# A change to a kernel

A Trainium2 kernel in raw Bass. Each change is traced through the code before it is run; then its result is given, and at the end why.

## The inputs

From the reference program:

~~~python
D_MODEL = 1024
BATCH = 1
SEQ = 256
DEPTH = 2
N_NSA_HEADS = 8
N_NSA_KV = 2
NSA_GROUP = N_NSA_HEADS // N_NSA_KV
N_SB_HEADS = 4
N_FOX_HEADS = 4
HEAD_DIM = D_MODEL // (N_NSA_HEADS + N_SB_HEADS + N_FOX_HEADS)
MIX_WIDTH = (N_NSA_HEADS + N_SB_HEADS + N_FOX_HEADS) * HEAD_DIM
ROPE_DIM = HEAD_DIM // 4
ROPE_THETA = 500000.0
CMP_BLOCK = 32
CMP_STRIDE = 16
CMP_HIDDEN = HEAD_DIM
SEL_BLOCK = 64
SEL_TOPK = 16
WINDOW = 512
Q_BLOCK = 128
SEL_Q_BLOCK = 32
MEM_LEN = 256
N_MEM_HEADS = 4
MEM_HEAD_DIM = 64
D_FF = 2816
CONV_WIDTH = 3
EPS = 1e-6
NSA_Q = N_NSA_HEADS * HEAD_DIM
NSA_KV = N_NSA_KV * HEAD_DIM
NSA_GATES = 3 * N_NSA_HEADS
SB_W = N_SB_HEADS * HEAD_DIM
FOX_W = N_FOX_HEADS * HEAD_DIM
IN_COLS = NSA_Q + 6 * NSA_KV + NSA_GATES + 3 * SB_W + 3 * FOX_W + N_FOX_HEADS
GRID_W = 64
CTX_LEN = 256
N_MIXERS = 2
RET_HEADS = 4
RET_QK_DIM = D_MODEL // RET_HEADS
RET_V_DIM = 2 * D_MODEL // RET_HEADS
RET_CHUNK = 128
DECAY_EXP_FWD = 5.0
DECAY_EXP_BWD = 5.5
def setup_inputs(seed=0):
    out = dict(first_inputs(seed))
    for name, value in second_inputs(seed + 1).items():
        if name != "x":
            out[name + "_2"] = value
    return out
def setup_inputs(seed=0):
    import zlib
    import numpy as np
    out = dict(_drawn_inputs(seed))
    spreads = {}
    factors = {'norm_mix': 3.144,
     'b_forget': 3.522,
     'cmp_pe_k': 8.0,
     'norm_cross': 8.0,
     'norm_mem': 8.0,
     'conv_b': 4.748,
     'norm_mix_2': 3.9,
     'norm_ffn_2': 6.535,
     'final_norm_2': 2.715}
    for name, (base, spread) in spreads.items():
        noise = np.random.default_rng([zlib.crc32(name.encode()), seed]).standard_normal(out[name].shape)
        drawn = base * np.exp(spread * noise) if base else spread * noise
        out[name] = __import__('jax').numpy.asarray(drawn.astype(out[name].dtype))
    for name, factor in factors.items():
        out[name] = (out[name] * factor).astype(out[name].dtype)
    return out
~~~

## The kernel

This version passes the check below. Parts that the changes do not touch are left out, as marked.

~~~python
import numpy as np
from contextlib import ExitStack
import concourse.bass as bass
from concourse import mybir
S = 256
D = 1024
KB = D // 128
DEPTH = 2
DH = 64
D_FF = 2816
FB = D_FF // 128
NC_BLK = 16
N_CMP = 15
CMP_L = 32
# ... lines 15 to 21 left out
FIRST = ["qkv", "mkv", "out", "mq", "mo", "up", "down"]
# ... lines 23 to 33 left out
def stage_table():
# ... lines 35 to 43 left out
    assert j == DEPTH * N_MOD
# ... lines 45 to 62 left out
V_CW = _take(DEPTH * 2 * FB * 3)
V_CB = _take(DEPTH * 2 * FB)
V_BF = _take(DEPTH * 4)
V_PE = _take(DEPTH * 2 * CMP_L)
# ... lines 67 to 87 left out
def constants():
    c = np.zeros((128, NCONST), np.float32)
    p = np.arange(128)[:, None]
    f = np.arange(128)[None, :]
# ... lines 92 to 98 left out
    for qt in range(2):
        n = np.arange(NC_BLK)[None, :]
        ok = (n < N_CMP) & (16 * n + CMP_L - 1 <= qt * 128 + p)
        c[:, C_CMP + qt * NC_BLK:C_CMP + (qt + 1) * NC_BLK] = np.where(ok, 0, NEG)
    for j in range(4):
        for g in range(2):
            c[:, C_BM + 2 * j + g] = (np.arange(128) // NC_BLK == g * 4 + j) & (np.arange(128) % NC_BLK < N_CMP)
    c[:, C_SUM4:C_SUM4 + 2 * NC_BLK] = p % (2 * NC_BLK) == np.arange(2 * NC_BLK)[None, :]
    c[:, C_SUMG:C_SUMG + 28] = p % 32 == np.arange(28)[None, :]
    c[:, C_EPS] = EPS
    return c
def rope_first():
# ... lines 111 to 117 stand in the diff
    inv = 10000.0 ** (-np.arange(64, dtype=np.float64) / 64)
    t = np.arange(S)
    out = np.zeros((128, 4, S))
    for half, pos in enumerate((t // 64, t % 64)):
        ang = inv[:, None] * pos[None, :]
        out[:, half] = np.concatenate([np.cos(ang)] * 2)
        out[:, 2 + half] = np.concatenate([-np.sin(ang), np.sin(ang)])
    return np.ascontiguousarray(out.reshape(128, -1).astype(np.float32))
def decays():
    out = np.zeros((RET_HEADS, 128, 4, S))
    i = np.arange(S)[None, :]
    j = np.arange(S)[:, None]
    for h in range(RET_HEADS):
# ... lines 131 to 133 left out
        out[h] = np.concatenate([own, ctx]).reshape(4, 128, S).transpose(1, 0, 2)
# ... lines 135 to 149 left out
def transformer(nc, xT_d, memT_d, ctxT_d, cond_d, stream_d, vecs_d, const_d, rope1_d, rope2_d, decay_d,
# ... lines 151 to 154 left out
    with ctx:
# ... lines 156 to 160 left out
        WH = sb("WH", [128, 2, PIECE], F32R)
# ... lines 162 to 175 left out
        still = sb("still", [128, 512], BF16)
# ... lines 177 to 187 left out
        w2 = sb("w2", [64, 2, DH])
        csum = sb("csum", [128, 2, DH])
# ... lines 190 to 202 left out
        mod = sb("mod", [128, DEPTH * 48])
# ... lines 204 to 208 left out
        def at(name, shape, kb, dt=F32):
            return nc.alloc_sbuf_tensor_at(name, shape, dt, offset=arena_at + kb * 1024)
        P = at("P", [128, 22, S], 0)
        memT = at("memT", [128, KB, S], 48)
        Vt = at("Vt", [128, 12, 128], 22)
        W1k = at("W1k", [128, CMP_L, DH], 28)
        W1v = at("W1v", [128, CMP_L, DH], 36)
        rows_k = at("rows_k", [128, CMP_L, 2 * NC_BLK], 44)
# ... lines 217 to 224 left out
        swapped = [at("swapped0", [128, 2, S], 66), mq]
# ... lines 226 to 230 left out
        Q2 = at("Q2", [128, 8, S], 0)
# ... lines 232 to 245 left out
        projs = ctx.enter_context(nc.psum_tensor("projs", [128, 2, 512], F32))
        acc = [accs[:, i, :] for i in range(4)]
        proj = [projs[:, i, :] for i in range(2)]
# ... lines 249 to 256 left out
        in_rope1, in_rope2, in_gw, in_w1v, in_w1k, in_w2 = (
            sem(n) for n in ("in_rope1", "in_rope2", "in_gw", "in_w1v", "in_w1k", "in_w2"))
# ... lines 259 to 264 left out
        bank_free = [sem("bank_free0"), sem("bank_free1")]
# ... lines 266 to 272 left out
        in_swap = [sem("in_swap0"), sem("in_swap1")]
# ... lines 274 to 322 left out
        def loop(eng, steps, step, chain=None, per=0, peel=0):
# ... lines 324 to 334 left out
        def _(sp):
# ... lines 336 to 350 left out
            sp.dma_start(rope1[:], rope1_d).then_inc(in_rope1, 16)
# ... lines 352 to 371 left out
        def _(act):
# ... lines 373 to 375 left out
            def split(r, s):
                act.wait_ge(loaded, r + 1)
                A(WH[:, s, :], ring[:, r % RING, :], ACT.Copy).then_inc(wh_ready, 1)
# ... lines 379 to 381 left out
            def split_both(r):
                act.wait_ge(loaded, r + 1)
                A(WH[:, 0, :], ring[:, r % RING, :], ACT.Copy).then_inc(wh_ready, 2)
            def weights(k, evac=None, per=0, peel=0, before=None, tail=None, after=None, evac_first=False, banks=True, late=None, raw=None):
                st = TABLE[k]
                def step(i, last):
                    if last and raw:
                        split_ahead(TABLE[k + 1]["r0"] + 1)
                        act.wait_ge(mm_done, i * 2 + (st["p0"] + 1))
                        split_both(TABLE[k + 1]["r0"])
                        raw()
                        return
                    if late and is_first(i):
                        late()
                    if late and is_first(i) and not last:
                        for s in range(2):
                            act.wait_ge(mm_done, st["p0"] + s + 1)
                            split(next_piece(st, i, s), s)
                        if evac:
                            evac(0, 0)
                        return
                    for s in range(2):
                        if last and s == 1 and tail:
                            tail()
                        act.wait_ge(mm_done, i * 2 + (st["p0"] + s + 1))
                        if before:
                            before(i, s)
                        if evac and evac_first:
                            evac(i, s)
                        if not last:
                            split(next_piece(st, i, s), s)
                        elif k + 1 < len(TABLE):
                            split(TABLE[k + 1]["r0"] + s, s)
                        if late and evac and s == 0 and type(i) is int and i == 1:
                            evac(0, 1)
                            continue
                        if late and evac and s == 1 and type(i) is int and i == 1:
                            evac(1, 0)
                        if evac and not evac_first:
                            evac(i, s)
                if after:
                    for i in range(st["steps"]):
                        step(i, i + 1 == st["steps"])
                        after(i)
                else:
                    loop(act, st["steps"], step, chain, per, peel)
                if evac and banks:
                    n["q"] += st["steps"]
            def upper(step, count):
                act.wait_ge(prod_ready, count)
                A(FH[:, step, :], prod[:], ACT.Copy).then_inc(fh_ready, 1)
            def copy_to(dst, scale=1.0):
                def evac(i, s):
                    A(dst(i * 2 + s), proj[s][:, 0:S], ACT.Copy, scale=scale).then_inc(bank_free[s], 1)
                return evac
            def square(src, m, kb):
                if kb >= 4:
                    act.wait_ge(sq_used, 8 * m + kb - 3)
                A(scr1[:, kb % 4, :], src[:, kb, :], ACT.Square).then_inc(sq_ready, 1)
# ... lines 441 to 451 left out
            def raw_high(gain, kb, sel):
                A(AH[:, kb, sel, :], x[:, kb, :], ACT.Copy, scale=gain[:, kb:kb + 1]).then_inc(nh_ready, 1)
            def raw_squares():
# ... lines 455 to 458 left out
                A(rms[:], misc[:, 0:S], ACT.Copy).then_inc(sum_ready, 1)
                n["norm"] += 1
                n["split"] += 1
            def raw_root():
# ... lines 463 to 465 left out
            def raw_norm(k, gain, sel, blocks, shift=None, ready=None, after=None):
                def begin():
# ... lines 468 to 471 left out
                    for kb in range(KB):
                        act.wait_ge(x_ready, n["x"] + kb // blocks + 1)
# ... lines 474 to 481 left out
            def norm(src, shift=None, sel=0, final=False, squared=False, ahead=None, between=None):
                if not squared:
                    for kb in range(KB):
                        square(src, n["norm"], kb)
# ... lines 486 to 501 left out
            def attend(units):
# ... lines 503 to 523 left out
                def turned_copy(v):
# ... lines 525 to 531 left out
                    else:
                        A(PT[:, u % 2, :, 0:w], turned_of(u, un)[:, :, 0:w], ACT.Copy).then_inc(pt_ready, 1)
                def out_block(v):
                    act.wait_ge(pv_done, u0 + v + 1)
                    A(AH[:, units[v]["b"], 0, :], ob[n["o"] % 2][:, 0:S], ACT.Copy).then_inc(oh_ready, 1)
# ... lines 537 to 547 left out
            for i in range(DEPTH):
                k0 = i * len(FIRST)
                if i == 0:
# ... lines 551 to 560 left out
                    A(WX[:], ring[:, 1, :], ACT.Copy).then_inc(wh_ready, 1)
                    act.wait_ge(in_ones, 16)
                    raw_squares()
                def memory_kv(step, s):
                    A((mq if step == 0 else mk)[:, s, :], proj[s][:, 0:S], ACT.Copy).then_inc(bank_free[s], 1)
                def turned_out(t, dst, bank):
                    act.wait_ge(turn_mm, 4 * i + t + 1)
                    A(dst, bank.rearrange("p (a n) -> p a n", a=4), ACT.Copy).then_inc(turned, 1)
                def memory_high(*blocks):
                    for kb in blocks:
                        high(n["scaled"], kb, sel=1)
                def swap(part, step, b0, nb):
                    for s in range(2):
                        act.wait_ge(bank_free[s], n["q"] + step + 2)
                    if i or part > 1:
# ... lines 576 to 593 stand in the diff
                        act.dma_start(w2[:], w2_d[i]).then_inc(in_w2, 16)
                        act.dma_start(W1v[:], w1_d[i, 1]).then_inc(in_w1v, 16)
                        act.dma_start(W1k[:], w1_d[i, 0]).then_inc(in_w1k, 16)
# ... lines 597 to 604 left out
                    if step == 4 and i == 0:
                        act.wait_ge(in_const, 16)
                        A(identb[:], ident, ACT.Copy)
                        A(mqkb[:], const[:, C_MQK:C_MQK + 128], ACT.Copy)
                        A(mkqb[:], const[:, C_MKQ:C_MKQ + 128], ACT.Copy)
                    if step == 5:
# ... lines 611 to 613 left out
                        A(csum[:], accs[:, 0:2, 0:DH], ACT.Copy).then_inc(part_ready, 1)
# ... lines 615 to 625 left out
                    if step == 7:
# ... lines 627 to 632 left out
                        A(kcmp[:, 0:NC_BLK], acc[1][:, 0:NC_BLK], ACT.Copy).then_inc(kc_ready, 1)
# ... lines 634 to 636 left out
                    if step == 8:
                        act.wait_ge(st_mm, i + 1)
                        A(sT[:], accs[:, 2:4, 0:S], ACT.Copy).then_inc(st_ready, 1)
                        turned_out(1, Vt[:, 4:8, :], ob[0])
                        memory_high(6, 7)
                    if step == 9:
                        act.wait_ge(cc_mm, i + 1)
                        A(CC[:], ob[0][:, 0:S], ACT.Copy).then_inc(cc_ready, 1)
# ... lines 645 to 647 left out
                    if step == 11:
                        act.wait_ge(pct_mm, i + 1)
                        A(PcT[:], acc[1][:, 0:S], ACT.Copy).then_inc(pct_ready, 1)
# ... lines 651 to 657 stand in the diff
                weights(k0 + 1, memory_kv, after=lambda step: aside(MIX + step))
                if i == DEPTH - 1:
                    act.wait_ge(nl_ready, 8 * n["split"])
                    act.dma_start(ctxT[:], ctxT_d).then_inc(in_ctx, 16)
                attend(units_first())
                raw_norm(k0 + 2, vecs[:, V_CROSS + i * KB:V_CROSS + (i + 1) * KB], 1, 2)
                weights(k0 + 3, late=raw_root)
                n["q"] += 1
                attend(units_memory())
                if i == DEPTH - 1:
# ... lines 668 to 670 left out
                raw_norm(k0 + 4, vecs[:, V_FFN + i * KB:V_FFN + (i + 1) * KB], 1, 2)
                def up(step, s):
# ... lines 673 to 676 left out
                    w2 = vecs[:, bass.ds(V_CW + i * 2 * FB * 3 + 2 * 2 * FB + j, 1)]
                    cb = vecs[:, bass.ds(V_CB + i * 2 * FB + j, 1)]
                    act.wait_ge(bank_free[s], step + (n["q"] + 2))
                    if s == 0 and not is_first(step):
                        act.wait_ge(prod_ready, step + n["pair"])
                    A(cv[:, s, :], us[:, s, :], ACT.Identity, bias=cb, scale=w2).then_inc(tap_ready, 1)
# ... lines 683 to 689 left out
                weights(k0 + 5, up, peel=2, late=raw_root)
# ... lines 691 to 693 left out
                if i == 0:
                    raw_norm(k0 + 6, vecs[:, V_MIX + KB:V_MIX + 2 * KB], 0, 2)
                else:
                    weights(k0 + 6, tail=squares(2))
                    n["x"] += 4
            K = DEPTH * len(FIRST)
            def second_ffn(k, layer):
                def swiglu(step, s):
                    if s == 0:
                        if is_first(step):
                            act.preload_act_table(ACT.Silu)
                        act.wait_ge(bank_free[0], step + (n["q"] + 2))
# ... lines 706 to 708 left out
                weights(k, swiglu, peel=2, late=raw_root)
# ... lines 710 to 712 left out
                else:
                    weights(k + 1, tail=squares(1))
# ... lines 715 to 734 left out
            def swap(rot, steps):
                what, h = (Q2, K2)[rot // 4], rot % 4
                for s in range(2):
                    act.wait_ge(bank_free[s], n["q"] + steps + 1)
                act.wait_ge(swap_used, 4 * DEPTH + rot - 1)
# ... lines 740 to 747 stand in the diff
                        square(ctxT, n["norm"], kb)
                if step == 3:
                    root()
# ... lines 751 to 759 stand in the diff
            n["scaled"] += 1
            def keys(i, s):
                A(K2[:, i * 2 + s, :], proj[s][:], ACT.Copy, scale=256 ** -0.5).then_inc(bank_free[s], 1)
            weights(K + 2, keys, after=lambda step: swap(4 + step, step + 1))
# ... lines 764 to 767 left out
            def ret_root(h):
                act.wait_ge(ret_ms, h + 1)
                A(rms[:], proj[0][:, 0:S], ACT.Sqrt, bias=eps, scale=1.0 / 512).then_inc(ret_rms, 1)
            def ret_high(h):
                act.wait_ge(ret_t, h + 1)
                A(GH[:, 4 * h:4 * h + 4, :], G2[:, 4 * h:4 * h + 4, :], ACT.Copy).then_inc(ret_h, 1)
            def values(i, s):
                h, part = divmod(2 * i + s, 4)
                if part == 3:
                    for t in range(2):
                        A(V2[:, h % 2, t, :], acc[t], ACT.Copy).then_inc(ret_v, 1)
            def heads(i, s):
# ... lines 780 to 789 left out
            weights(K + 3, heads, before=values, after=lambda step: None, banks=False)
# ... lines 791 to 795 left out
            raw_norm(K + 4, gs[:, 1, :], 0, 1, shift=mod_of(0, 3), after=last_head)
            second_ffn(K + 5, 0)
            def conv_in(i, s):
                if s == 0:
                    act.wait_ge(bank_free[0], i + (n["q"] + 2))
                    A(cv[:, 0, :], cv[:, 0, :], ACT.Identity, bias=cvs[:, 0, S:S + 1]).then_inc(silu_ready, 1)
                else:
                    act.wait_ge(prod_ready, i + (n["pair"] + 1))
                    A(CV[:, i, :], CU[:, i, 1:S + 1], ACT.Copy, scale=vecs[:, bass.ds(i + (V_CW2 + KB), 1)]).then_inc(tap_ready, 1)
            weights(K + 7, conv_in, peel=2, late=raw_root)
            n["pair"] += KB
            def conv_upper(i, s):
                act.wait_ge(prod_ready, i * 2 + (n["pair"] + s + 1))
                A(FH[:, i * 2 + s, :], prod[:], ACT.Copy).then_inc(fh_ready, 1)
            weights(K + 8, conv_upper)
            n["pair"] += KB
            raw_norm(K + 9, gs[:, 3, :], 0, 1, shift=mod_of(1, 3))
            second_ffn(K + 10, 1)
            norm(x, squared=True, final=True)
        @block.vector
        def _(dve):
# ... lines 817 to 825 left out
            def bank(step, s):
                return acc[2 + s] if type(step) is int and step == 1 else proj[s]
# ... lines 828 to 850 left out
            def weights(k, evac=None, per=0, peel=False, before=None, gate=None, into_x=False, after=None, raw=None, ahead=None, late=None):
# ... lines 852 to 940 left out
            def scaled(m, src, gain, kb, by):
                if kb >= 4:
                    dve.wait_ge(nl_ready, 8 * m + kb - 3)
                V.scalar_tensor_tensor(out=scr2[:, kb % 4, :], in0=src[:, kb, :], scalar=gain[:, kb:kb + 1], in1=by[:],
# ... lines 945 to 963 left out
            def norm(src, gain, sel=0, shift=None, final=None):
                root()
                m = n["split"]
                for kb in range(KB):
                    if final:
                        V.scalar_tensor_tensor(out=final[0][:, kb, :], in0=src[:, kb, :], scalar=gain[:, kb:kb + 1], in1=rstd[:],
                                               op0=ALU.mult, op1=ALU.mult).then_inc(final[1], 1)
                        continue
                    scaled(m, src, gain, kb, rstd)
# ... lines 973 to 1030 left out
            dve.sem_inc(bank_free[0], 1)
            dve.sem_inc(bank_free[1], 1)
            for i in range(DEPTH):
                k0 = i * len(FIRST)
                if i == 0:
                    dve.wait_ge(in_gain, 16)
                    dve.wait_ge(in_x, 16)
                    dve.wait_ge(in_x2, 16)
                    raw_lows(vecs[:, V_MIX:V_MIX + KB], 0)
                    split(0, 0, 0)
# ... lines 1041 to 1047 stand in the diff
                def turned_by(part, b0, nb):
                    dve.wait_ge(cos_done, 4 * i + part + 1)
                    V.tensor_tensor(P[:, b0:b0 + nb, :], P[:, b0:b0 + nb, :], cv[:, 0:nb, :], ALU.add).then_inc(rope_done, 1)
                    dve.wait_ge(rope_done, 4 * i + part + 1)
                def memory_scaled(*blocks):
                    for kb in blocks:
                        scaled(n["split"], memT, gain_m, kb, rstd_m)
                def memory_low(*blocks):
# ... lines 1056 to 1085 stand in the diff
                                                   vecs[:, V_BF + 4 * i:V_BF + 4 * i + 4].unsqueeze(1).to_broadcast([128, 2, 4]), ALU.add))
                        V.scalar_tensor_tensor(out=fa[:], in0=fu[:], scalar=-1.0, in1=fu[:], op0=ALU.mult, op1=ALU.max).then_inc(fa_ready, 1)
                        memory_low(0, 1)
# ... lines 1089 to 1120 left out
                def mixed(step, s):
                    blk = ORDER[2 * step + s]
                    if blk < 8:
                        ins = V.scalar_tensor_tensor(out=P[:, blk, :], in0=bank(step, s)[:, 0:S], scalar=DH ** -0.5, in1=rstd,
                                                     op0=ALU.mult, op1=ALU.mult)
                    else:
                        ins = V.tensor_tensor(P[:, blk, :], bank(step, s)[:, 0:S], rstd, ALU.mult)
                    ins.then_inc(bank_free[s], 1)
                weights(k0, before=mixed, after=aside, late=root)
# ... lines 1130 to 1132 left out
                weights(k0 + 1)
                n["q"] += MIX + 2
                attend(units_first())
                weights(k0 + 2, into_x=True, raw=(vecs[:, V_CROSS + i * KB:V_CROSS + (i + 1) * KB], 1))
                def cross_q(step, s):
                    V.scalar_tensor_tensor(out=mq[:, s, :], in0=proj[s][:, 0:S], scalar=64 ** -0.5, in1=rstd,
                                           op0=ALU.mult, op1=ALU.mult).then_inc(bank_free[s], 1)
                weights(k0 + 3, before=cross_q, late=root)
                n["q"] += 1
                attend(units_memory())
                weights(k0 + 4, into_x=True, raw=(vecs[:, V_FFN + i * KB:V_FFN + (i + 1) * KB], 1))
                def taken(step, s):
                    V.tensor_tensor(us[:, s, :], bank(step, s)[:, 0:S], rstd, ALU.mult).then_inc(bank_free[s], 1)
# ... lines 1146 to 1159 left out
                weights(k0 + 5, up, per=2, before=taken, late=root)
# ... lines 1161 to 1165 left out
                if i == 0:
                    weights(k0 + 6, into_x=True, raw=(vecs[:, V_MIX + KB:V_MIX + 2 * KB], 0))
                else:
                    weights(k0 + 6, into_x=True)
            K = DEPTH * len(FIRST)
# ... lines 1171 to 1173 left out
            def modulations(layer):
                dve.wait_ge(consumed, TABLE[K + (0, 7)[layer]]["r0"])
# ... lines 1176 to 1197 left out
            def second_ffn(k, layer):
                def product(step, s):
                    V.tensor_tensor(cvs[:, s, :], bank(step, s)[:, 0:S + 2], rstd1[:], ALU.mult).then_inc(bank_free[s], 1)
                    if s == 1:
                        dve.wait_ge(bank_free[1], step + (n["q"] + 2))
# ... lines 1203 to 1209 left out
                weights(k, swiglu, before=product, late=root)
                n["gated"] += FB
                n["pair"] += FB
                n["silu"] += FB
                if layer == 0:
                    weights(k + 1, gate=mod_of(layer, 5), into_x=True, raw=(gs[:, 2, :], 0, mod_of(1, 0)), ahead=lambda: modulations(1))
# ... lines 1216 to 1222 stand in the diff
                what, h = (Q2, K2)[rot // 4], rot % 4
                dve.wait_ge(cos_done, 4 * DEPTH + rot + 1)
                V.tensor_tensor(what[:, 2 * h:2 * h + 2, 0:S], what[:, 2 * h:2 * h + 2, 0:S], cv[:], ALU.add).then_inc(rope_done, 1)
                dve.wait_ge(rope_done, 4 * DEPTH + rot + 1)
            def context(step):
                if step == 0:
                    dve.wait_ge(in_rope2, 16)
                    for kb in range(KB):
# ... lines 1231 to 1239 stand in the diff
                if step in (6, 8):
                    for kb in range(2 * step - 12, 2 * step - 8):
                        low(n["split"], kb, sel=1, shift=modc[:, 0:8])
                if step in (4, 6):
                    for kb in range(2 * step - 8, 2 * step - 4):
                        scaled(n["split"], ctxT, gs[:, 4, :], kb, rstd_m)
            weights(K, after=context)
# ... lines 1247 to 1255 stand in the diff
                dve.wait_ge(ret_sc, h + 1)
                dve.wait_ge(in_decay[h % 2], 16 * (h // 2 + 1))
                for b in range(2):
                    V.tensor_tensor(W2[:, h, 2 * b:2 * b + 2, :].rearrange("p a n -> p (a n)"), proj[b],
# ... lines 1260 to 1277 left out
                if part == 3:
                    for t in range(2, 4):
                        V.tensor_copy(V2[:, h % 2, t, :], acc[t]).then_inc(ret_v, 1)
# ... lines 1281 to 1289 stand in the diff
                    if part == 2:
                        decayed(0)
                if part == 3:
# ... lines 1293 to 1299 left out
            weights(K + 3, heads, before=values, after=lambda step: None)
# ... lines 1301 to 1305 left out
            weights(K + 4, gate=mod_of(0, 2), into_x=True, raw=(gs[:, 1, :], 0, mod_of(0, 3)), after=last_head)
            second_ffn(K + 5, 0)
            def conv_in(i, s):
                V.tensor_tensor(cvs[:, s, :], bank(i, s)[:, 0:S + 2], rstd1[:], ALU.mult).then_inc(bank_free[s], 1)
                if s == 1:
                    dve.wait_ge(bank_free[1], i + (n["q"] + 2))
# ... lines 1312 to 1322 left out
            weights(K + 7, conv_taps, per=1, before=conv_in, late=root)
# ... lines 1324 to 1328 left out
            def conv_gate(i, s):
                V.tensor_tensor(cvs[:, s, :], proj[s][:, 0:S + 2], rstd1[:], ALU.mult).then_inc(bank_free[s], 1)
                dve.wait_ge(bank_free[s], i + (n["q"] + 2))
# ... lines 1332 to 1336 left out
            weights(K + 8, conv_lower, before=conv_gate)
            n["gated"] += 8
            n["pair"] += KB
            weights(K + 9, gate=mod_of(1, 2), into_x=True, raw=(gs[:, 3, :], 0, mod_of(1, 3)))
            second_ffn(K + 10, 1)
            norm(x, vecs[:, V_FINAL:V_FINAL + KB], final=(ybuf, y_ready))
        @block.gpsimd
        def _(pool):
# ... lines 1345 to 1349 left out
            for buf in swapped:
# ... lines 1351 to 1355 left out
            for i in range(DEPTH):
                def compressed_rows(which, blk, out):
                    pe0 = V_PE + (2 * i + which) * CMP_L
                    for g in range(2):
                        own = slice(64 * g, 64 * g + 64)
                        src = P[own, blk, :].rearrange("p (n r) -> p r n", r=16)
                        for half in range(2):
                            ins = G.tensor_tensor(out[own, 16 * half:16 * half + 16, NC_BLK * g:NC_BLK * g + N_CMP], src[:, :, half:half + N_CMP],
                                                  vecs[own, pe0 + 16 * half:pe0 + 16 * half + 16].unsqueeze(2).to_broadcast([64, 16, N_CMP]),
                                                  ALU.add)
# ... lines 1366 to 1372 stand in the diff
                if i == 0:
                    pool.wait_ge(in_vec, 16)
                compressed_rows(1, 15, rows_v)
                if i == 0:
                    pool.wait_ge(in_rope1, 16)
# ... lines 1378 to 1397 left out
                                    ALU.subtract).then_inc(fl2_ready, 1)
                n["fh"] += FB
            pool.wait_ge(in_rope2, 16)
# ... lines 1401 to 1407 stand in the diff
            pool.wait_ge(mm_done, TABLE[DEPTH * len(FIRST) + 6]["p0"])
            G.memset(CU[:, :, 0:1], 0.0).then_inc(p_chain, 1)
            G.memset(CU[:, :, S + 1:S + 2], 0.0).then_inc(p_chain, 1)
# ... lines 1411 to 1413 left out
        def _(pe):
            T = nc.tensor
            n = dict(norm=0, split=0, raw=0, q=0, u=0, soft=0, o=0, bank=0)
            def mm(out, lhsT, rhs, start, stop):
                return T.matmul(out, lhsT, rhs, start=start, stop=stop, skip_group_check=True)
# ... lines 1419 to 1438 left out
            def make(k, hi, lo, w=S, fresh=False, after=None, raw=False):
# ... lines 1440 to 1443 left out
                def step(i, banks=proj, ago=0):
                    for s in range(2):
                        pe.wait_ge(wh_ready, i * 2 + (st["p0"] + s + 1))
                        if banks is proj:
                            pe.wait_ge(bank_free[s], i + (q - ago))
                        for kb in range(KB):
                            mm(banks[s][:, 0:w], upper(s, kb), hi(kb), kb == 0, False)
                            mm(banks[s][:, 0:w], upper(s, kb), lo(kb), False, False)
                        pe.wait_ge(consumed, piece_place(st, i, s) + 1)
                        for kb in range(KB):
                            ins = mm(banks[s][:, 0:w], lower(s, kb), hi(kb), False, kb == KB - 1)
                        ins.then_inc(mm_done, 1)
                def first_step():
                    pe.wait_ge(wh_ready, st["p0"] + 2)
                    for s in range(2):
                        pe.wait_ge(bank_free[s], q)
                    for kb in range(KB):
                        pe.wait_ge(nh_ready, normed + kb + 1)
                        for s in range(2):
                            mm(proj[s][:, 0:w], upper(s, kb), hi(kb), kb == 0, False)
                        pe.wait_ge(nl_ready, normed + kb + 1)
                        for s in range(2):
                            mm(proj[s][:, 0:w], upper(s, kb), lo(kb), False, False)
                    for s in range(2):
                        pe.wait_ge(consumed, piece_place(st, 0, s) + 1)
                        for kb in range(KB):
                            ins = mm(proj[s][:, 0:w], lower(s, kb), hi(kb), False, kb == KB - 1)
                        ins.then_inc(mm_done, 1)
                def raw_step():
                    turn_over(2)
                    for s in range(2):
                        if k:
                            pe.wait_ge(wh_ready, st["p0"] + s + 1)
                        pe.wait_ge(bank_free[s], q)
                    if k == 0:
                        for s in range(2):
                            pe.wait_ge(wh_ready, s + 1)
                            for kb in range(KB):
                                pe.wait_ge(nh_ready, kb + 1)
                                mm(proj[s][:, 0:w], upper(0, kb) if s == 0 else WX[:, 128 * kb:128 * kb + 128], hi(kb), kb == 0, False)
                    else:
                        for kb in range(KB):
                            pe.wait_ge(nh_ready, normed + kb + 1)
                            for s in range(2):
                                mm(proj[s][:, 0:w], upper(0, kb) if s == 0 else WX[:, 128 * kb:128 * kb + 128], hi(kb), kb == 0, False)
                    for kb in range(KB):
                        pe.wait_ge(nl_ready, normed + kb + 1)
                        for s in range(2):
                            mm(proj[s][:, 0:w], upper(0, kb) if s == 0 else WX[:, 128 * kb:128 * kb + 128], lo(kb), False, False)
                    summed(0)
                    summed(1)
                    for s in range(2):
                        pe.wait_ge(consumed, piece_place(st, 0, s) + 1)
                        for kb in range(KB):
# ... lines 1498 to 1500 left out
                            ins = mm(proj[s][:, 0:w], lower(s, kb), hi(kb), False, kb == KB - 1)
# ... lines 1502 to 1577 left out
            def add_gated(k, done, blocks):
                pe.wait_ge(fl2_ready, done + 2)
                add(k, lambda s0, s: FH[:, s0 * 2 + s, :], lambda s0, s: FL[:, s0 * 2 + s, :],
                    after_first=lambda: pe.wait_ge(fl2_ready, done + blocks))
            def attend(units, before=None, fill=0):
# ... lines 1583 to 1614 left out
                def turn(v):
# ... lines 1616 to 1633 left out
                    blocks = ((0, 0), (128, 256), (256, 128), (384, 384)) if un["kind"] == "full" else ((0, 0), (128, 128), (256, 256))
# ... lines 1635 to 1680 left out
            for i in range(DEPTH):
                k0 = i * len(FIRST)
# ... lines 1683 to 1702 left out
                def aside(step):
# ... lines 1704 to 1777 left out
                for s in range(2):
                    pe.wait_ge(bank_free[s], n["q"] + 1)
# ... lines 1780 to 1790 left out
                pe.wait_ge(bank_free[0], n["q"] + 1)
                pe.wait_ge(bank_free[1], n["q"] + 1)
# ... lines 1793 to 1797 left out
            K = DEPTH * len(FIRST)
# ... lines 1799 to 1807 left out
            def context(step):
# ... lines 1809 to 1813 left out
            make(K, X(AH), X(AL), fresh=True, after=context)
            make(K + 1, X(AH), X(AL), after=lambda step: context(4 + step))
            n["split"] += 1
            pe.wait_ge(nl_ready, 8 * n["split"])
            make(K + 2, XM(AH), XM(AL), 2 * S)
            def ret_scores(h):
                if h == 0:
                    pe.wait_ge(rope_done, 4 * DEPTH + 8)
# ... lines 1822 to 1825 left out
                for jt in range(4):
                    for c in range(2):
                        ins = mm(proj[jt // 2][:, jt % 2 * S:jt % 2 * S + S], K2[:, 2 * h + c, 128 * jt:128 * jt + 128], Q2[:, 2 * h + c, :],
# ... lines 1829 to 1840 left out
            def ret_norm(h):
                pe.wait_ge(ret_w, 2 * min(h + 1, RET_HEADS - 1) + 2)
                for b in range(4):
                    pe.wait_ge(ret_sq, 2 * h + b // 2 + 1)
                    ins = mm(proj[0][:, 0:S], ones, scr2[:, b, :], b == 0, b == 3)
                ins.then_inc(ret_ms, 1)
            st = TABLE[K + 3]
            for s in range(2):
                pe.wait_ge(bank_free[s], n["q"] + 1)
            for p in range(16):
# ... lines 1851 to 1855 left out
                for c in range(2):
                    for t in range(4):
                        own = slice(128 * (t % 2), 128 * (t % 2) + 128)
                        rows = WH[:, s, 512 * c:512 * c + 512]
                        mm(acc[t], AH[:, 2 * part + c, t // 2, own], rows, part == 0 and c == 0, False)
                        mm(acc[t], AL[:, 2 * part + c, t // 2, own], rows, False, False)
# ... lines 1862 to 1871 left out
                if part == 3:
                    if h + 1 < RET_HEADS:
                        ret_scores(h + 1)
                    else:
                        pe.wait_ge(ret_w, 2 * RET_HEADS)
                        turn_over(6, proj[1])
                    ret_out(h)
            pe.wait_ge(ret_l, RET_HEADS - 1)
            add(K + 4, lambda s0, s: GH[:, s0 * 2 + s, :], lambda s0, s: GL[:, s0 * 2 + s, :],
                after_first=lambda: ret_norm(RET_HEADS - 1), until=(6, lambda: pe.wait_ge(ret_l, RET_HEADS)))
            G0 = FB * DEPTH
            second_ffn(K + 5, G0 + FB)
            make(K + 7, XS(AHs), XS(ALs), S + 2, raw=True)
            make(K + 8, XS(AHs), XS(ALs), S + 2)
            add_gated(K + 9, G0 + FB, 8)
            second_ffn(K + 10, G0 + 2 * FB + 8)
            norm(False)
def outputs_first(w):
    kb, nb = w.shape[0] // 128, w.shape[1] // 128
    return w.reshape(kb, 128, nb, 128).transpose(2, 1, 0, 3).reshape(nb, 128, kb * 128)
def inputs_first(w):
    return w.reshape(w.shape[0] // 128, 128, w.shape[1])
def columns(v):
    return v.reshape(-1, 128).T
def features_first(a):
    return np.ascontiguousarray(a.reshape(S, KB, 128).transpose(2, 1, 0))
def layout(inp):
# ... lines 1899 to 1904 stand in the diff
    qs, ksb, vsb, qf, kf, vf = (slice(o + 256 * c, o + 256 * c + 256) for c in range(6))
# ... lines 1906 to 1912 stand in the diff
        pieces["out", i] = inputs_first(np.concatenate([wo[:512][perm], wo[512:]], 0))
        pieces["mq", i] = outputs_first(a["w_mq"][i])
        pieces["mo", i] = inputs_first(a["w_mo"][i])
        up = outputs_first(a["w_up"][i])
        pieces["up", i] = np.stack([up[:FB], up[FB:]], 1).reshape(2 * FB, 128, PIECE)
        pieces["down", i] = inputs_first(a["w_down"][i])
        pieces["ada", i] = a["ada_w_2"][i].T.reshape(N_MOD, 128, PIECE)
        pieces["f13", i] = np.stack([outputs_first(a["ffn_w1_2"][i]), outputs_first(a["ffn_w3_2"][i])], 1).reshape(2 * FB, 128, PIECE)
# ... lines 1921 to 1923 left out
    v = a["ret_w_qkvg_2"][0][:, 2 * D:4 * D].reshape(4, 2, 128, RET_HEADS, 512)
    pieces["rv", 0] = v.transpose(3, 0, 2, 1, 4).reshape(16, 128, PIECE)
    pieces["ro", 0] = inputs_first(a["ret_w_o_2"][0])
    c = outputs_first(a["conv_w_in_2"][0])
    pieces["cx", 1] = np.stack([c[8:16], c[16:24]], 1).reshape(16, 128, PIECE)
# ... lines 1929 to 1931 left out
    ada = np.concatenate([pieces["ada", i] for i in range(DEPTH)])
    for at, (name, i, n, per_step) in enumerate(STAGES):
        assert len(pieces[name, i]) == n, (name, len(pieces[name, i]), n)
        st, w = TABLE[at], pieces[name, i]
        stream[st["r0"]], stream[st["r0"] + 1] = w[0], w[1]
        for step in range(st["steps"]):
# ... lines 1938 to 1943 left out
    for at, name in ((V_MIX, "norm_mix"), (V_CROSS, "norm_cross"), (V_MEM, "norm_mem"), (V_FFN, "norm_ffn"),
                     (V_CW, "conv_w"), (V_CB, "conv_b"), (V_ADAB, "ada_b_2"),
                     (V_MIX2, "norm_mix_2"), (V_FFN2, "norm_ffn_2"), (V_CW2, "conv_w_2")):
        t = columns(a[name].reshape(-1))
        v[:, at:at + t.shape[1]] = t
    v[:, V_BF:V_BF + 8] = a["b_forget"].reshape(1, -1)
# ... lines 1950 to 1963 stand in the diff
def kernel(**inputs):
    import concourse.bacc as bacc
    from concourse.bass_utils import run_bass_kernel_spmd
# ... lines 1967 to 1973 left out
    return np.ascontiguousarray(y.transpose(2, 1, 0).reshape(1, S, D))
~~~

## The check

Each version is built for the chip and then run in the instruction-level simulator with its race detector on. The run must end, and the outputs must be finite and agree with the reference within bounds. A version can fail by a data race, a semaphore race, a deadlock, NaN or inf, wrong values, a read of memory that it has not written, or a refusal by the build. The simulator fills memory that was never written with NaN and refuses most reads of bytes that still belong to an earlier tile.

## Change 1, to the kernel above

~~~diff
--- before.py
+++ after.py
@@ -111,7 +111,7 @@
     inv = 500000.0 ** (-np.arange(8, dtype=np.float64) / 8)
     ang = inv[:, None] * np.arange(S)[None, :]
     cos, sin = np.ones((64, S)), np.zeros((64, S))
-    cos[0:8], cos[8:16], sin[0:8], sin[8:16] = np.cos(ang), np.cos(ang), -np.sin(ang), np.sin(ang)
+    cos[0:16:2], cos[1:16:2], sin[0:16:2], sin[1:16:2] = np.cos(ang), np.cos(ang), -np.sin(ang), np.sin(ang)
     t = np.stack([np.concatenate([a, a]) for a in (cos, sin)], 1)
     return np.ascontiguousarray(t.astype(np.float32))
 def rope_second():
@@ -576,18 +576,9 @@
                         act.wait_ge(swap_used, 4 * i + part - 1)
                     else:
                         act.wait_ge(swap_zero, 2)
-                    for r in (0, 64):
-                        for dst, src in ((r, r + 8), (r + 8, r)):
-                            act.dma_start(swapped[part % 2][dst:dst + 8, 0:nb, :], P[src:src + 8, b0:b0 + nb, :]).then_inc(in_swap[part % 2], 16)
+                    for to in range(2):
+                        act.dma_start(swapped[part % 2][to:128:2, 0:nb, :], P[1 - to:128:2, b0:b0 + nb, :]).then_inc(in_swap[part % 2], 16)
                 def aside(step):
-                    if step == 1:
-                        swap(0, 0, 8, 1)
-                    if step == 2:
-                        swap(1, 1, 9, 2)
-                    if step == 3:
-                        swap(2, 2, 0, 2)
-                    if step == 4:
-                        swap(3, 3, 2, 2)
                     if step == 0:
                         act.wait_ge(mm_done, TABLE[k0]["p0"])
                         act.dma_start(gw[:], gw_d[i]).then_inc(in_gw, 16)
@@ -651,7 +642,11 @@
                         turned_out(2, Vt[:, 8:12, :], acc[0])
                     if step == 12:
                         turned_out(3, Vm[:], misc)
-                weights(k0, after=aside, late=raw_root)
+                def partners(step, s):
+                    if s == 0 and 1 <= step <= 4:
+                        b0, nb = ((8, 1), (9, 2), (0, 2), (2, 2))[step - 1]
+                        swap(step - 1, step - 1, b0, nb)
+                weights(k0, partners, after=aside, banks=False, late=raw_root)
                 n["q"] += MIX
                 n["split"] += 1
                 n["scaled"] += 1
@@ -740,8 +735,6 @@
                 for dst, src in ((0, 64), (64, 0)):
                     act.dma_start(swapped[rot % 2][dst:dst + 64, :, :], what[src:src + 64, 2 * h:2 * h + 2, 0:S]).then_inc(in_swap[rot % 2], 16)
             def context(step):
-                if step < 4:
-                    swap(step, step + 1)
                 if step in (0, 1):
                     act.wait_ge(in_ctx, 16)
                     for kb in range(4 * step, 4 * step + 4):
@@ -751,9 +744,15 @@
                 if step in (5, 7):
                     for kb in range(2 * step - 10, 2 * step - 6):
                         high(n["scaled"], kb, shift=modc[:, 0:8], sel=1)
-            weights(K, copy_to(lambda j: Q2[:, j, :]), after=context)
+            def queries(i, s):
+                A(Q2[:, i * 2 + s, :], proj[s][:, 0:S], ACT.Copy).then_inc(bank_free[s], 1)
+                if s == 0 and i:
+                    swap(i - 1, i)
+            weights(K, queries, after=context)
             def gate(i, s):
                 A(G2[:, i * 2 + s, :], proj[s][:, 0:S], ACT.Silu).then_inc(bank_free[s], 1)
+                if s == 0 and i == 0:
+                    swap(3, 0)
             act.preload_act_table(ACT.Silu)
             weights(K + 1, gate, after=lambda step: context(4 + step))
             n["split"] += 1
@@ -1041,7 +1040,7 @@
                     split_ahead(1, 1)
                 gain_m = vecs[:, V_MEM + i * KB:V_MEM + (i + 1) * KB]
                 def sine(part, nb):
-                    dve.wait_ge(in_swap[part % 2], 64 * (2 * i + part // 2 + 1))
+                    dve.wait_ge(in_swap[part % 2], 32 * (2 * i + part // 2 + 1))
                     V.tensor_tensor(cv[:, 0:nb, :], swapped[part % 2][:, 0:nb, :],
                                     rope1[:, 1, :].unsqueeze(1).to_broadcast([128, nb, S]), ALU.mult).then_inc(swap_used, 1)
                     dve.wait_ge(swap_used, 4 * i + part + 1)
@@ -1056,30 +1055,31 @@
                     for kb in blocks:
                         low(n["split"], kb, sel=1)
                 def aside(step):
+                    if step == 2:
+                        if i == 0:
+                            dve.wait_ge(in_rope1, 16)
+                        sine(0, 1)
                     if step == 3:
                         dve.wait_ge(in_gw, 16 * (i + 1))
                         V.tensor_tensor(gwg[:], gw[:], vecs[:, V_MIX + i * KB:V_MIX + i * KB + KB].unsqueeze(2).to_broadcast([128, KB, 32]),
                                         ALU.mult).then_inc(gwg_ready, 1)
-                        if i == 0:
-                            dve.wait_ge(in_rope1, 16)
-                        sine(0, 1)
                         turned_by(0, 8, 1)
+                        sine(1, 2)
                         if i == 0:
                             root(rstd_m)
                     if step == 4:
                         if i == 0:
                             dve.wait_ge(in_vec, 16)
-                        sine(1, 2)
                         turned_by(1, 9, 2)
+                        sine(2, 2)
                         memory_scaled(0, 1)
                         dve.wait_ge(gate_mm, i + 1)
                         V.tensor_tensor(prod[:], ob[0][:, 0:S], rstd, ALU.mult).then_inc(gl_ready, 1)
                     if step == 5:
-                        sine(2, 2)
                         turned_by(2, 0, 2)
+                        sine(3, 2)
                         memory_scaled(2, 3)
                     if step == 6:
-                        sine(3, 2)
                         turned_by(3, 2, 2)
                         dve.wait_ge(gates_ready, i + 1)
                         chain.link(V.tensor_tensor(fu[:], ob[0][:, 0:56].rearrange("p (t c) -> p t c", t=2)[:, :, 24:28],
@@ -1216,7 +1216,7 @@
                 else:
                     weights(k + 1, gate=mod_of(layer, 5), into_x=True)
             def sine(rot):
-                dve.wait_ge(in_swap[rot % 2], 64 * 2 * DEPTH + 32 * (rot // 2 + 1))
+                dve.wait_ge(in_swap[rot % 2], 32 * 2 * DEPTH + 32 * (rot // 2 + 1))
                 V.tensor_tensor(cv[:], swapped[rot % 2][:], rope2[:, 2 * S:4 * S].rearrange("p (a n) -> p a n", a=2), ALU.mult).then_inc(swap_used, 1)
                 dve.wait_ge(swap_used, 4 * DEPTH + rot + 1)
             def turned_by(rot):
@@ -1231,9 +1231,10 @@
                         V.scalar_tensor_tensor(out=x[:, kb, :], in0=x[:, kb, :], scalar=vecs[:, V_FINAL1 + kb:V_FINAL1 + kb + 1], in1=rstd[:],
                                                op0=ALU.mult, op1=ALU.mult).then_inc(x_ready, 1)
                     n["x"] += KB
+                if 3 <= step <= 6:
+                    turned_by(step - 3)
                 if 2 <= step <= 5:
                     sine(step - 2)
-                    turned_by(step - 2)
                 if step == 3:
                     root(rstd_m)
                     dve.wait_ge(in_ctx, 16)
@@ -1247,9 +1248,9 @@
             weights(K + 1, after=lambda step: context(4 + step))
             n["split"] += 1
             def keys(step):
-                if step >= 2:
-                    sine(step + 2)
-                    turned_by(step + 2)
+                if step >= 1:
+                    sine(step + 3)
+                    turned_by(step + 3)
             weights(K + 2, after=keys)
             n["q"] += 4 + 8 + 4
             def decayed(h):
@@ -1281,9 +1282,6 @@
             def heads(i, s):
                 h, part = divmod(2 * i + s, 4)
                 if h == 0:
-                    if part == 0:
-                        sine(6)
-                        turned_by(6)
                     if part == 1:
                         sine(7)
                         turned_by(7)
@@ -1366,7 +1364,7 @@
                             ins.then_inc(kb_ready, 1)
                     pool.wait_ge(kb_ready, 8 * i + (4 if which else 8))
                 def cosine(part, b0, nb):
-                    pool.wait_ge(in_swap[part % 2], 64 * (2 * i + part // 2 + 1))
+                    pool.wait_ge(in_swap[part % 2], 32 * (2 * i + part // 2 + 1))
                     G.tensor_tensor(P[:, b0:b0 + nb, :], P[:, b0:b0 + nb, :],
                                     rope1[:, 0, :].unsqueeze(1).to_broadcast([128, nb, S]), ALU.mult).then_inc(cos_done, 1)
                 pool.wait_ge(bank_free[1], q + 2)
@@ -1401,7 +1399,7 @@
             rot = 0
             for what in (Q2, K2):
                 for h in range(RET_HEADS):
-                    pool.wait_ge(in_swap[rot % 2], 64 * 2 * DEPTH + 32 * (rot // 2 + 1))
+                    pool.wait_ge(in_swap[rot % 2], 32 * 2 * DEPTH + 32 * (rot // 2 + 1))
                     G.tensor_tensor(what[:, 2 * h:2 * h + 2, 0:S], what[:, 2 * h:2 * h + 2, 0:S],
                                     rope2[:, 0:2 * S].rearrange("p (a n) -> p a n", a=2), ALU.mult).then_inc(cos_done, 1)
                     rot += 1
@@ -1899,6 +1897,9 @@
     a = {k: np.asarray(v) for k, v in inp.items()}
     heads = np.arange(8).reshape(2, 4).T.reshape(-1)
     perm = (heads[:, None] * DH + np.arange(DH)[None, :]).reshape(-1)
+    beside = np.concatenate([np.arange(16).reshape(2, 8).T.reshape(-1), np.arange(16, DH)])
+    perm_q = (heads[:, None] * DH + beside[None, :]).reshape(-1)
+    two = np.concatenate([beside, DH + beside])
     o = 512
     kc, vc, ks, vs, kw, vw = (slice(o + 128 * c, o + 128 * c + 128) for c in range(6))
     o += 768 + 24
@@ -1906,7 +1907,8 @@
     pieces = {}
     for i in range(DEPTH):
         w = a["w_in"][i]
-        blocks = np.concatenate([w[:, :512][:, perm]] + [w[:, c] for c in (qs, qf, kc, ks, kw, ksb, kf, vc, vs, vw, vsb, vf)], 1)
+        blocks = np.concatenate([w[:, :512][:, perm_q]] + [w[:, c] for c in (qs, qf)] + [w[:, c][:, two] for c in (kc, ks, kw)]
+                                + [w[:, c] for c in (ksb, kf, vc, vs, vw, vsb, vf)], 1)
         pieces["qkv", i] = outputs_first(blocks)[ORDER]
         pieces["mkv", i] = outputs_first(np.concatenate([a["w_mv"][i], a["w_mk"][i]], 1))
         wo = a["w_out"][i]
@@ -1950,14 +1952,16 @@
     for i in range(DEPTH):
         for which, name in ((0, "cmp_pe_k"), (1, "cmp_pe_v")):
             at = V_PE + (2 * i + which) * CMP_L
-            v[:, at:at + CMP_L] = np.concatenate([a[name][i].T] * 2)
+            pe = a[name][i].T if which else a[name][i].T[beside]
+            v[:, at:at + CMP_L] = np.concatenate([pe] * 2)
     v[:, V_FINAL:V_FINAL + KB] = columns(a["final_norm_2"])
     v[:, V_FINAL1:V_FINAL1 + KB] = columns(a["norm_final"])
     f0 = IN_COLS - 4
     gw = np.stack([np.concatenate([a["w_in"][i][:, 1280:1304], a["w_in"][i][:, f0:], np.zeros((D, 4), np.float32)], 1)
                    .reshape(KB, 128, 32).transpose(1, 0, 2) for i in range(DEPTH)])
-    w1 = np.stack([np.stack([np.concatenate([a[n_][i].transpose(1, 0, 2)] * 2) for n_ in ("cmp_wk1", "cmp_wv1")]) for i in range(DEPTH)])
-    w2 = np.stack([np.stack([a[n_][i] for n_ in ("cmp_wk2", "cmp_wv2")], 1) for i in range(DEPTH)])
+    w1 = np.stack([np.stack([np.concatenate([a[n_][i].transpose(1, 0, 2)[rows]] * 2)
+                             for n_, rows in (("cmp_wk1", beside), ("cmp_wv1", np.arange(DH)))]) for i in range(DEPTH)])
+    w2 = np.stack([np.stack([a["cmp_wk2"][i][:, beside], a["cmp_wv2"][i]], 1) for i in range(DEPTH)])
     return dict(xT=features_first(a["x"][0]), memT=features_first(a["mem"][0]), ctxT=features_first(a["ctx_2"][0]),
                 cond=np.ascontiguousarray(np.stack([a["c_2"][0], a["c_ctx_2"]])), stream=stream, vecs=v, const=constants(), rope1=rope_first(), rope2=rope_second(), decay=decays().reshape(RET_HEADS, 128, 4 * S),
                 gw=np.ascontiguousarray(gw), w1=np.ascontiguousarray(w1), w2=np.ascontiguousarray(w2))
~~~

### Trace

1. The hunks, in order.
 - `rope_first`: rotation rows become interleaved pairs 2j, 2j+1.
 - ACT first `swap`: four 8-row DMAs become two DMAs at partition step 2, still on `in_swap[part % 2]`. The calls leave `aside`.
 - `weights(k0, partners, ..., banks=False)`: `swap` now runs as an `evac`.
 - Second `swap`: calls move from `context` into `queries` and `gate`.
 - DVE first `sine`: threshold 64 to 32, each `sine` one step earlier than its `turned_by`, with shared `cv`.
 - DVE second half: `context`, `keys` and `heads` are shifted likewise. Base is now `32 * 2 * DEPTH`.
 - Pool `cosine` and the second cosine loop: thresholds.
 - `layout`: columns of q, kc, ks, kw, the key position table, and `cmp_wk1`/`cmp_wk2` are permuted by `beside`.

2. Does the table match the permutation? `beside` is 0,8,1,9,...,7,15,16..63, so row 2j holds feature j and row 2j+1 holds feature j+8. The slices `cos[0:16:2]` and `cos[1:16:2]` are 8 rows each, as is `ang`. Row 2j gets x_j·cos − x_(j+8)·sin. Row 2j+1 gets x_(j+8)·cos + x_j·sin. That is the old rotation. `np.concatenate([a, a])` puts the second head at row 64, which is even, so pairs stay inside a head.

3. Are the partner rows right? For `to=0`, destination rows 0,2,...,126 take `P[1:128:2]`, rows 1,3,...,127. For `to=1` the reverse. Both have 64 rows. Rows 16..63 of each head, formerly zero in layer 0, now hold neighbour values; they are finite and `sine` multiplies them by 0. Every row of `[0:nb]` is written, so no stale byte is read.

4. Is partition step 2 legal? The step is in dim 0. The Trainium skill, on DMA, says the partition comes from dim 0 and warns about later dims that step partitions; none here does. Its one-row rule for dim 0 is stated for compute engines. The two DMAs write disjoint partitions. With a slowest dim of 64, k is 16, well below the descriptor limit.

5. Semaphore counts. Each first-half swap gives 2·16 = 32. Buffer 0 takes parts 0 and 2, buffer 1 takes parts 1 and 3: 64 per layer, 128 after two. Layer 0 part 0 waits 32, part 2 waits 64; layer 1 part 3 waits 32·(2+1+1) = 128. Second half: 128 + 32·(rot//2+1), so rot 7 waits 256, with four swaps of 32 on each buffer. Correct. Can swap 2's increments satisfy the wait for swap 0? Swap 2 is issued only after `swap_used` ≥ 4i+1, and `sine(0)` came after the full 32.

6. When does `partners` run? `late` is set. Step 0 calls `evac(0, 0)`, a no-op. At i=1, s=0 calls `evac(0, 1)` and continues; s=1 calls `evac(1, 0)`, hence `swap(0, 0, 8, 1)`, then `evac(1, 1)`. Steps 2, 3 and 4 call swap 1, 2 and 3 at s=0. No swap is doubled or lost. The bank waits are q+2, q+3, q+4, q+5: the counts after `mixed` of steps 0..3, the same `step` arguments as before. The queue count stays right: `banks=False` skips the addition, and `n["q"] += MIX` follows.

7. Can a swap in mid-step starve a split? At step 3, s=0, ACT has split piece (4,0) and waits `swap_used` ≥ 4i+1 from DVE `aside(2)`. DVE step 2 splits the pieces of step 3, whose uppers ACT made in its step 2. `aside(2)` needs swap 0, issued in ACT step 1. At step 4, s=0, swap 3 needs `sine(1)` in `aside(3)`. Before it stands `turned_by(0)`, waiting on pool `cosine(0)`, which needs only swap 0 and earlier pool work. `in_gw` was issued in ACT step 0. There is no cycle in the printed lines. Part of the pool's sequence is left out.

8. `sine(0)` moved to `aside(2)` with its `in_rope1` wait. The rope1 DMA is on SP; its place relative to ring loads is left out. The pool already waits on that semaphore for the old first rotation, but the DVE's need is a step earlier. Nothing printed shows a dependence on a later piece.

9. Does the early `sine` overwrite `cv`? The order is sine 0, turned 0, sine 1, turned 1, and so on. `turned_by` ends with a wait on `rope_done`, so its read of `cv` is finished. Printed asides use `scr2`, `prod`, `gwg`, not `cv`. Layer 1's reuse follows the whole of the previous up and down stages. For buffers, swap 2 waits for sine 0 and swap 3 for sine 1. In layer 1, swap 1 writes `mq` half a step sooner; its memory-attention readers ended before the FFN.

10. Second half, K. At `queries(1, 0)`, `swap(0, 1)` waits both banks ≥ q+2; step 0 has given both. At (3,0), `swap(2, 3)` reads Q2 blocks 4,5 and waits q+4, met after step 2; its `swap_used` ≥ 4·DEPTH+1 comes from DVE `context(2)`, which needs swap 0. After K, `n["q"]` grows by 4, so `swap(3, 0)` in `gate(0, 0)` waits for old q+5, both evacuations of step 3 included. It also needs sine 1, in DVE `context(3)` before `root(rstd_m)`. ACT's `root()` ran at `context(3)`, before K+1. No cycle.

11. DVE `context`: sines 0..3 at steps 2..5, turned 0..3 at steps 3..6, `turned_by` first. Sine 3 at step 5 finds swap 3 issued in K+1's step 0. `cv` is safe again through `rope_done`.

12. K+2: ACT swaps 4..7 follow steps 0..3 and need sines 2..5. DVE does sines 4,5,6 at steps 1,2,3. Swap 6 after ACT step 2 needs sine 4 (DVE step 1); sine 6 at DVE step 3 needs swap 6. Swap 7 needs sine 5 (DVE step 2). Sine 7 remains in `heads`. All eight rotations run once, so `rope_done` reaches 4·DEPTH+8 before `ret_scores(0)` proceeds.

13. Is the permutation consistent in attention? q (`perm_q`), ks, kw and kc (`two`) share `beside`, so dot products are unchanged. Compressed keys: the position table `[beside]` matches kc rows; `cmp_wk1` after `transpose(1,0,2)` has features first, indexed by `[rows]`; hidden units stay put; `cmp_wk2[:, beside]` gives `kcmp` in q's order. Values, their weights and `w_out` with `perm` are unpermuted. Stick-breaking and forgetting heads use unchanged columns and unrotated blocks. Array shapes are the same.

14. Weighing: the riskiest new access is the partition-stepped DMA into `swapped`, closed for completion by the 32-multiples in `sine` and `cosine`, and for reuse by the `swap_used` wait. The remaining doubt is the unseen SP and pool order around `in_rope1`, and how the build treats partition step 2. No printed line leads to a fault; the forecast is a pass.

Verdict before the run: it passes the check (chance of passing: 84 in 100).

### Result

The version passed the check. It also gave the right result on a Trainium2 chip.

## Why change 1 passed

A near version deadlocked:

~~~text
DeadlockException: Deadlock detected!
simulate(): machine quiescent with 11 timeline(s) still parked — deadlock:
  Core 0: ACT waits for DVE, DVE waits for ACT.
  The program has branches, so an instruction said to be still to come may never run.
  Core 0: ACT is stuck at I-338 (DMACopy, kernel.py:580): swap_used (Sem153) is 0 and must be >= 1. DVE I-2598 (TensorTensor, kernel.py:1044) would add 1, but comes 3 instructions after I-2593, where DVE is stuck; 15 more instructions would add to it.
[cut]
~~~

From that version to this one (the hunks that bear on the fault; 3 others are left out):

~~~diff
--- before.py
+++ after.py
@@ -1056,12 +1056,14 @@
                         low(n["split"], kb, sel=1)
                 def aside(step):
+                    if step == 2:
+                        if i == 0:
+                            dve.wait_ge(in_rope1, 16)
+                        sine(0, 1)
                     if step == 3:
                         dve.wait_ge(in_gw, 16 * (i + 1))
                         V.tensor_tensor(gwg[:], gw[:], vecs[:, V_MIX + i * KB:V_MIX + i * KB + KB].unsqueeze(2).to_broadcast([128, KB, 32]),
                                         ALU.mult).then_inc(gwg_ready, 1)
-                        if i == 0:
-                            dve.wait_ge(in_rope1, 16)
-                        sine(0, 1)
                         turned_by(0, 8, 1)
+                        sine(1, 2)
                         if i == 0:
                             root(rstd_m)
@@ -1069,15 +1071,14 @@
                         if i == 0:
                             dve.wait_ge(in_vec, 16)
-                        sine(1, 2)
                         turned_by(1, 9, 2)
+                        sine(2, 2)
                         memory_scaled(0, 1)
                         dve.wait_ge(gate_mm, i + 1)
                         V.tensor_tensor(prod[:], ob[0][:, 0:S], rstd, ALU.mult).then_inc(gl_ready, 1)
                     if step == 5:
-                        sine(2, 2)
                         turned_by(2, 0, 2)
+                        sine(3, 2)
                         memory_scaled(2, 3)
                     if step == 6:
-                        sine(3, 2)
                         turned_by(3, 2, 2)
                         dve.wait_ge(gates_ready, i + 1)
~~~

The riskiest spot is `swap` called as an `evac`. In ACT's `weights` step 3, s=0, ACT runs `split(next_piece(st, i, s), s)`, then `partners` calls `swap(2, ...)`. That waits `act.wait_ge(swap_used, 4 * i + part - 1)`, which is 1 for i=0, part=2. Only after this does ACT reach s=1 and split the second piece of step 4.

The first increment of `swap_used` is `sine(0, 1)`. Here it stands in DVE `aside(2)`, which needs from ACT only pieces that ACT made in its own step 2 and swap 0 from its step 1.

The near version kept `sine(0, 1)` in `aside(3)`, behind DVE's step 3. Its message has ACT stuck with `swap_used` at 0 needing 1, and DVE stuck at I-2593, shortly before the TensorTensor I-2598 that would add 1. What I-2593 waits for is not named; likely it is the step 4, s=1 upper half that ACT makes after `swap(2, ...)`.

`swap(3, ...)` at step 4, s=0 needs 2. `sine(1, 2)` in `aside(3)` gives it, while the near version's `aside(4)` would close the same ring (not run). The rule comes from the code: each engine runs its stream in order, so a wait put before a split must be met by work that does not need that split.

The trace in hindsight. The forecast was right. Step 7 decided it: it traced `swap(2, ...)` to `sine(0)` in `aside(2)` and `swap(3, ...)` to `sine(1)` in `aside(3)`, the edges the near version lacked. Step 1 is false in "`context`, `keys` and `heads` are shifted likewise": in `keys` each `sine` and its `turned_by` stay together, both one step earlier, and in `heads` pair 6 leaves for `keys` while pair 7 stays together. Only in `context` does each `sine` come one step before its `turned_by`: the sines stay at steps 2 to 5 while `turned_by` moves later. Steps 11 and 12 have this right. Steps 7 and 8 left the pool's sequence and the SP place of `in_rope1` open because lines are left out, and step 14 left open the build's view of partition step 2; the pass and the right result on the chip settle these for this kernel.

To carry over. When a swap with a semaphore wait moves from after a step to between its two splits, check that the increment it needs comes from the other engine's earlier step, not from work behind the split still to be made.
